# A change to a kernel

A Trainium2 kernel in Tile. Each change is traced through the code before it is run; then its result is given, and at the end why.

## The inputs

From the reference program:

~~~python
D_MODEL = 2048
BATCH = 1
SEQ = 256
DEPTH = 1
MEM_LEN = 256
CONV_WIDTH = 1024
CONV_K = 31
SSM_WIDTH = 1024
SSM_GROUP = 16
SSM_GROUPS = SSM_WIDTH // SSM_GROUP
SSM_STATE = 64
XA_HEADS = 4
XA_HEAD_DIM = D_MODEL // XA_HEADS
D_FF = 5632
FFN_K = 3
EPS = 1e-6
DT_MIN = 1e-3
DT_MAX = 1e-1
IN_COLS = 2 * CONV_WIDTH + SSM_WIDTH + 2 * D_MODEL
kernel_name = "griffin_gated_conformer_s5_hybrid"
_drawn_inputs = setup_inputs
def setup_inputs(seed: int = 0) -> dict:
    key = jax.random.key(seed)
    ks = iter(jax.random.split(key, 40))
    def nrm(shape, scale):
        return jax.random.normal(next(ks), shape, jnp.float32) * scale
    def gain(shape):
        return 1.0 + nrm(shape, 0.02)
    L = DEPTH
    n = jnp.arange(SSM_STATE, dtype=jnp.float32)
    a_re = -0.5 + nrm((L, SSM_GROUPS, SSM_STATE), 0.01)
    a_im = math.pi * n[None, None, :] + nrm((L, SSM_GROUPS, SSM_STATE), 0.01)
    log_dt = jax.random.uniform(next(ks), (L, SSM_GROUPS), jnp.float32,
                                math.log(DT_MIN), math.log(DT_MAX))
    return {
        "x": nrm((BATCH, SEQ, D_MODEL), 1.0),
        "mem": nrm((BATCH, MEM_LEN, D_MODEL), 1.0),
        "mix_norm_g": gain((L, D_MODEL)),
        "w_in": nrm((L, D_MODEL, IN_COLS), D_MODEL ** -0.5),
        "conv_dw_w": nrm((L, CONV_K, CONV_WIDTH), CONV_K ** -0.5),
        "conv_dw_b": nrm((L, CONV_WIDTH), 0.02),
        "conv_ln_g": gain((L, CONV_WIDTH)),
        "conv_ln_b": nrm((L, CONV_WIDTH), 0.02),
        "conv_w_pw": nrm((L, CONV_WIDTH, D_MODEL), CONV_WIDTH ** -0.5),
        "ssm_a_re": a_re,
        "ssm_a_im": a_im,
        "ssm_log_dt": log_dt,
        "ssm_b_re": nrm((L, SSM_GROUPS, SSM_STATE, SSM_GROUP), (2 * SSM_GROUP) ** -0.5),
        "ssm_b_im": nrm((L, SSM_GROUPS, SSM_STATE, SSM_GROUP), (2 * SSM_GROUP) ** -0.5),
        "ssm_c_re": nrm((L, SSM_GROUPS, SSM_GROUP, SSM_STATE), SSM_STATE ** -0.5),
        "ssm_c_im": nrm((L, SSM_GROUPS, SSM_GROUP, SSM_STATE), SSM_STATE ** -0.5),
        "ssm_d": nrm((L, SSM_WIDTH), 1.0),
        "ssm_w_glu": nrm((L, SSM_WIDTH, 2 * D_MODEL), SSM_WIDTH ** -0.5),
        "w_out": nrm((L, D_MODEL, D_MODEL), D_MODEL ** -0.5),
        "xa_norm_g": gain((L, D_MODEL)),
        "mem_norm_g": gain((L, D_MODEL)),
        "xa_w_q": nrm((L, D_MODEL, D_MODEL), D_MODEL ** -0.5),
        "xa_w_kv": nrm((L, D_MODEL, 2 * D_MODEL), D_MODEL ** -0.5),
        "xa_w_o": nrm((L, D_MODEL, D_MODEL), D_MODEL ** -0.5),
        "ffn_norm_g": gain((L, D_MODEL)),
        "ffn_w_up": nrm((L, D_MODEL, 2 * D_FF), D_MODEL ** -0.5),
        "ffn_dw_w": nrm((L, FFN_K, 2 * D_FF), FFN_K ** -0.5),
        "ffn_w_down": nrm((L, D_FF, D_MODEL), D_FF ** -0.5),
        "final_norm_g": gain((D_MODEL,)),
    }
def setup_inputs(seed=0):
    import zlib
    import numpy as np
    out = dict(_drawn_inputs(seed))
    spreads = {}
    factors = {'mix_norm_g': 5.92,
     'conv_dw_b': 4.057,
     'conv_ln_g': 6.924,
     'conv_ln_b': 8.0,
     'ssm_a_re': 8.0,
     'ssm_a_im': 3.495,
     'ssm_log_dt': 3.572,
     'ssm_b_re': 4.967,
     'ssm_b_im': 4.943,
     'ssm_c_re': 4.972,
     'ssm_c_im': 4.917,
     'xa_norm_g': 8.0,
     'mem_norm_g': 8.0,
     'ffn_norm_g': 3.976,
     'final_norm_g': 2.733}
    for name, (base, spread) in spreads.items():
        noise = np.random.default_rng([zlib.crc32(name.encode()), seed]).standard_normal(out[name].shape)
        drawn = base * np.exp(spread * noise) if base else spread * noise
        out[name] = __import__('jax').numpy.asarray(drawn.astype(out[name].dtype))
    for name, factor in factors.items():
        out[name] = (out[name] * factor).astype(out[name].dtype)
    return out
~~~

## The kernel

This version passes the check below.

~~~python
import math
from contextlib import ExitStack
import concourse.bass as bass
import concourse.tile as tile
from concourse import mybir
from concourse._compat import with_exitstack
F32 = mybir.dt.float32
F32R = mybir.dt.float32r
AF = mybir.ActivationFunctionType
ALU = mybir.AluOpType
AX = mybir.AxisListType
PSUM = bass.MemoryType.PSUM
DRAM = bass.MemoryType.DRAM
D = 2048
T = 256
EPS = 1e-6
MAGIC = 12582912.0
TWO_PI = 6.2831850
C1 = 6.28125
C2 = 0.0019353071795864769
PAIRS = (range(0, 6), range(6, 11))
XSCALE = 1.0 / math.sqrt(512.0)
PC = {}
_o = 0
for _n, _w in (("mix_g", 16), ("xa_g", 16), ("mem_g", 16), ("ffn_g", 16), ("fin_g", 16),
               ("cdw", 248), ("cdb", 8), ("lng", 8), ("lnb", 8), ("sd", 8),
               ("a_re", 32), ("a_im", 32), ("ldt", 32), ("fdw", 264)):
    PC[_n] = (_o, _o + _w)
    _o += _w
PCOLS = _o
CCOLS = 128 + 128 + 64
class Body:
    AHEAD = 2
    RAW = 3
    ROOM = 1.5
    def __init__(self, ctx, tc, i, out):
        self.ctx, self.tc, self.i, self.out = ctx, tc, i, out
        nc = self.nc = tc.nc
        self.const = ctx.enter_context(tc.tile_pool(name="const", bufs=1))
        self.wp = ctx.enter_context(tc.tile_pool(name="wp", bufs=1))
        self.xa = ctx.enter_context(tc.tile_pool(name="xa", bufs=1))
        self.sp = ctx.enter_context(tc.tile_pool(name="sp", bufs=1))
        self.mmp = ctx.enter_context(tc.tile_pool(name="mmp", bufs=2, space=PSUM))
        self.axp = ctx.enter_context(tc.tile_pool(name="axp", bufs=4, space=PSUM))
        self.dp = ctx.enter_context(tc.tile_pool(name="dp", bufs=1, space=DRAM))
        self.bg, self.later = [], []
        self.slot = self.loaded = self.prepped = 0
        self.raws, self.split = {}, {}
        self.spare = 0.0
        self.n = 0
        self.plan = self.order()
    def order(self):
        o = []
        def g(w, blocks, kqs):
            o.extend((w, nb, kq) for nb in blocks for kq in kqs)
        k4, k2 = range(4), range(2)
        g("w_in", (4, 5, 2, 0, 3, 1, *range(6, 14)), k4)
        g("xa_w_kv", range(8), k4)
        g("conv_w_pw", range(4), k2)
        for b in range(4):
            g("ssm_w_glu", (4 + b, b), k2)
        g("w_out", range(4), k4)
        g("xa_w_q", range(4), k4)
        g("xa_w_o", (0, 1), range(3))
        g("xa_w_o", (0, 1), (3,))
        g("xa_w_o", (2, 3), k4)
        for pairs in PAIRS:
            for q in pairs:
                g("ffn_w_up", (q, 11 + q), k4)
            g("ffn_w_down", range(4), pairs)
        return o
    def nm(self, s):
        self.n += 1
        return f"{s}_{self.n}"
    def st(self, shape=(128, 4, 256), dt=F32, tag="st", bufs=3):
        return self.sp.tile(list(shape), dt, tag=tag, name=self.nm(tag), bufs=bufs)
    def xc(self):
        return self.st(tag="xc", bufs=2)
    def aux(self):
        return self.axp.tile([128, 512], F32, tag="aux", name=self.nm("aux"))
    def par(self, name, j=0, n=1):
        a = PC[name][0] + j
        return self.prm[:, a:a + n]
    def setup(self):
        nc = self.nc
        self.cst = self.const.tile([128, CCOLS], F32, name="cst")
        self.prm = self.const.tile([128, PCOLS], F32, name="prm")
        self.col = self.const.tile([128, 4], F32, name="col")
        self.ident = self.cst[:, 0:128]
        self.ones = self.cst[:, 128:256]
        self.tv = self.cst[:, 256:320]
        nc.vector.memset(self.col[:, 0:1], EPS)
        nc.vector.memset(self.col[:, 1:2], math.pi / 2)
        self.epsc = self.col[:, 0:1]
        self.hpic = self.col[:, 1:2]
        nc.scalar.activation(self.col[:, 2:3], self.col[:, 0:1], AF.Tanh)
    def defer(self, k, fn, us=0.0):
        self.later.append((self.slot + k, us, fn))
    def spread(self, gen, cost, until):
        self.bg.append([gen, cost, until, 0.0, 0])
        return gen
    def step(self, b):
        try:
            c = next(b[0])
            if c < 0:
                b[4] = self.slot - c
                return 0.0
            b[1] -= c
            b[3] -= c
            return c
        except StopIteration:
            self.bg.remove(b)
            return 0.0
    def pump(self):
        self.spare = min(self.spare, 0.0) + self.ROOM
        for x in [x for x in self.later if x[0] <= self.slot]:
            self.later.remove(x)
            self.spare -= x[1]
            x[2]()
        for b in list(self.bg):
            b[3] += max(b[1], 0.5) / max(1, b[2] - self.slot)
        for b in list(self.bg):
            while b in self.bg and b[3] > 0 and b[4] <= self.slot and self.spare > 0:
                self.spare -= self.step(b)
        self.slot += 1
    def drain(self, g):
        for b in list(self.bg):
            if b[0] is g:
                while b in self.bg:
                    self.step(b)
    def load(self, n):
        while self.loaded < min(n, len(self.plan)):
            w, nb, kq = self.plan[self.loaded]
            raw = self.wp.tile([128, 4, 512], F32, tag="raw", name=self.nm("raw"), bufs=self.RAW)
            if self.loaded == 0:
                for h in range(2):
                    self.nc.sync.dma_start(out=raw[:, 2 * h:2 * h + 2, :], in_=self.i[w][nb, kq][:, 2 * h:2 * h + 2, :])
            else:
                self.nc.sync.dma_start(out=raw, in_=self.i[w][nb, kq])
            self.raws[self.loaded] = raw
            self.loaded += 1
    def prep(self, upto):
        nc = self.nc
        while self.prepped <= upto and self.prepped < 2 * len(self.plan):
            s = self.prepped
            i, h = divmod(s, 2)
            if h == 0:
                self.load(i + self.RAW)
            hi, lo = (self.wp.tile([128, 2, 512], F32R, tag=t, name=self.nm(t), bufs=self.AHEAD + 1) for t in ("hi", "lo"))
            src = self.raws[i][:, 2 * h:2 * h + 2, :]
            nc.scalar.copy(hi, src)
            nc.vector.tensor_sub(lo, src, hi.bitcast(F32))
            self.split[s] = hi, lo
            if h == 1:
                del self.raws[i]
            self.prepped += 1
    def piece(self, w, nb, kq):
        for h in range(2):
            assert self.plan[self.slot // 2] == (w, nb, kq) and self.slot % 2 == h
            self.prep(self.slot + self.AHEAD)
            hi, lo = self.split.pop(self.slot)
            for k in range(2):
                yield 2 * h + k, hi[:, k, :], lo[:, k, :]
            self.pump()
    def mm_piece(self, ps, w, nb, kq, xh, xl, first, last):
        nc = self.nc
        for kt, wh, wl in self.piece(w, nb, kq):
            for ct in range(4):
                o = ps[:, ct // 2, (ct % 2) * 256:(ct % 2) * 256 + 256]
                c = slice(ct * 128, ct * 128 + 128)
                st = first and kt == 0 and ct % 2 == 0
                nc.tensor.matmul(o, wh[:, c], xh[:, kt, :], start=st, stop=False, skip_group_check=True)
                nc.tensor.matmul(o, wh[:, c], xl[:, kt, :], start=False, stop=False, skip_group_check=True)
            for ct in range(4):
                o = ps[:, ct // 2, (ct % 2) * 256:(ct % 2) * 256 + 256]
                c = slice(ct * 128, ct * 128 + 128)
                nc.tensor.matmul(o, wl[:, c], xh[:, kt, :], start=False, stop=last and kt == 3, skip_group_check=True)
    def mm_tile(self):
        return self.mmp.tile([128, 2, 512], F32, tag="mm", name=self.nm("mm"))
    def gemm(self, w, nb, xs, kqs=None, after=None):
        ps = self.mm_tile()
        kqs = list(range(len(xs))) if kqs is None else kqs
        for n, kq in enumerate(kqs):
            self.mm_piece(ps, w, nb, kq, xs[n][0], xs[n][1], n == 0, n == len(kqs) - 1)
            if after is not None:
                after(n)
        return ps.rearrange("p a (b t) -> p (a b) t", b=2)
    def gemm_tok(self, w, nb, xs):
        nc = self.nc
        ps = self.mm_tile()
        for n, (xh, xl) in enumerate(xs):
            for kt, wh, wl in self.piece(w, nb, n):
                for mt in range(2):
                    m = slice(mt * 128, mt * 128 + 128)
                    st = n == 0 and kt == 0
                    nc.tensor.matmul(ps[:, mt, :], xh[:, kt, m], wh, start=st, stop=False)
                    nc.tensor.matmul(ps[:, mt, :], xl[:, kt, m], wh, start=False, stop=False)
                for mt in range(2):
                    m = slice(mt * 128, mt * 128 + 128)
                    nc.tensor.matmul(ps[:, mt, :], xh[:, kt, m], wl, start=False, stop=n == len(xs) - 1 and kt == 3)
        return ps
    def split_tiles(self, pool, tag, c, bufs=1):
        return tuple(pool.tile([128, 4, 256], F32R, tag=f"{tag}{x}{c}", name=self.nm(tag + x), bufs=bufs)
                     for x in "hl")
    def norm_split(self, src, gname, c, hi, lo):
        nc = self.nc
        for j in range(4):
            nc.scalar.activation(hi[:, j, :], src[:, j, :], AF.Copy, scale=self.par(gname, 4 * c + j))
        for j in range(4):
            nc.vector.scalar_tensor_tensor(out=lo[:, j, :], in0=src[:, j, :], scalar=self.par(gname, 4 * c + j),
                                           in1=hi[:, j, :].bitcast(F32), op0=ALU.mult, op1=ALU.subtract)
        self.spare -= 1.6
    def plain_split(self, src, hi, lo):
        self.nc.scalar.copy(hi, src)
        self.nc.vector.tensor_sub(lo, src, hi.bitcast(F32))
        self.spare -= 1.1
    def sq_acc(self, src, acc, first):
        nc = self.nc
        if first:
            nc.scalar.activation(acc, src, AF.Square)
        else:
            sq = self.st()
            nc.scalar.activation(sq, src, AF.Square)
            self.defer(1, lambda: nc.vector.tensor_add(acc, acc, sq), 1.1)
    def acc_tile(self):
        return self.sp.tile([128, 4, 256], F32, tag="acc", name=self.nm("acc"), bufs=1)
    def rs_tile(self):
        return self.sp.tile([128, 256], F32, tag="rs", name=self.nm("rs"), bufs=3)
    def fold(self, acc):
        nc = self.nc
        nc.vector.tensor_add(acc[:, 0:2, :], acc[:, 0:2, :], acc[:, 2:4, :])
        nc.vector.tensor_add(acc[:, 0, :], acc[:, 0, :], acc[:, 1, :])
        return acc[:, 0, :]
    def colsum(self, s):
        ps = self.aux()
        self.nc.tensor.matmul(ps[:, 0:256], self.ones, s, start=True, stop=True)
        return ps[:, 0:256]
    def root(self, ps, n, rs):
        nc = self.nc
        sd = self.rs_tile()
        nc.scalar.activation(sd, ps, AF.Sqrt, scale=1.0 / n, bias=self.epsc)
        nc.vector.reciprocal(rs, sd)
    def rs_later(self, acc, n, at):
        rs = self.rs_tile()
        box = []
        self.defer(at[0], lambda: self.fold(acc), 1.0)
        self.defer(at[1], lambda: box.append(self.colsum(acc[:, 0, :])))
        self.defer(at[2], lambda: self.root(box[0], n, rs), 1.7)
        return rs
    def bc4(self, rs):
        return rs.unsqueeze(1).to_broadcast([128, 4, 256])
    def scaled(self, out, ps, rs):
        self.nc.vector.tensor_tensor(out=out, in0=ps, in1=self.bc4(rs), op=ALU.mult)
        self.spare -= 1.2
    def store(self, dst, src, k=1):
        self.defer(k, lambda: self.nc.sync.dma_start(out=dst, in_=src))
    def ssm_prep(self, P):
        nc, par = self.nc, self.par
        v = nc.vector
        W = P.tile([128, 32, 32], F32, tag="co", name="ssw", bufs=1)
        k = [0]
        def new():
            k[0] += 1
            return W[:, k[0] - 1, :]
        def new4():
            k[0] += 4
            return W[:, k[0] - 4:k[0], :]
        ar, dt, va, th, f, t0, t1 = (new() for _ in range(7))
        ai = par("a_im", 0, 32)
        nc.scalar.activation(dt, par("ldt", 0, 32), AF.Exp)
        v.tensor_scalar(ar, par("a_re", 0, 32), -1e-4, None, ALU.min)
        yield -1
        v.tensor_mul(va, dt, ar)
        v.tensor_mul(th, dt, ai)
        v.tensor_scalar(t0, th, 1.0 / (2 * math.pi), MAGIC, ALU.mult, ALU.add)
        v.tensor_scalar(t0, t0, MAGIC, None, ALU.subtract)
        v.scalar_tensor_tensor(out=t1, in0=t0, scalar=-C1, in1=th, op0=ALU.mult, op1=ALU.add)
        v.scalar_tensor_tensor(out=t1, in0=t0, scalar=-C2, in1=t1, op0=ALU.mult, op1=ALU.add)
        v.tensor_scalar(f, t1, 1.0 / (2 * math.pi), None, ALU.mult)
        yield 0.8
        fk = P.tile([128, 4, 32], F32, name="fk")
        mg = P.tile([128, 4, 32], F32, name="mg")
        vk, rk = new4(), new4()
        for q in range(4):
            v.tensor_scalar(fk[:, q, :], f, float(q + 1), None, ALU.mult)
            v.tensor_scalar(vk[:, q, :], va, float(q + 1), None, ALU.mult)
        v.tensor_scalar(rk, fk, MAGIC, MAGIC, ALU.add, ALU.subtract)
        v.tensor_sub(fk, fk, rk)
        yield 1.0
        yield -1
        th2, sh = new(), new()
        sn, cs = new4(), new4()
        nc.scalar.activation(mg, vk, AF.Exp)
        nc.scalar.activation(th2, va, AF.Tanh, scale=0.5)
        nc.scalar.activation(sh, fk[:, 0, :], AF.Sin, scale=TWO_PI / 2)
        nc.scalar.activation(sn, fk, AF.Sin, scale=TWO_PI)
        nc.scalar.activation(cs, fk, AF.Abs)
        nc.scalar.activation(cs, cs, AF.Sin, scale=-TWO_PI, bias=self.hpic)
        yield -2
        v.tensor_mul(sn, sn, mg)
        v.tensor_mul(cs, cs, mg)
        self.r4, self.f4 = mg[:, 3, :], fk[:, 3, :]
        nr, den, zr, zi = (new() for _ in range(4))
        v.tensor_scalar(t0, th2, -1.0, 1.0, ALU.mult, ALU.add)
        v.reciprocal(t0, t0)
        v.tensor_mul(t0, t0, th2)
        v.tensor_mul(t1, sh, sh)
        v.tensor_mul(t1, t1, mg[:, 0, :])
        v.tensor_sub(nr, t0, t1)
        v.tensor_scalar(nr, nr, 2.0, None, ALU.mult)
        yield 1.3
        ni = sn[:, 0, :]
        v.tensor_mul(den, ar, ar)
        v.tensor_mul(t0, ai, ai)
        v.tensor_add(den, den, t0)
        v.reciprocal(den, den)
        v.tensor_mul(t0, nr, ar)
        v.tensor_mul(t1, ni, ai)
        v.tensor_add(t0, t0, t1)
        v.tensor_mul(zr, t0, den)
        v.tensor_mul(t0, ni, ar)
        v.tensor_mul(t1, nr, ai)
        v.tensor_sub(t0, t0, t1)
        v.tensor_mul(zi, t0, den)
        yield 1.5
        self.apr, self.api, self.apn = (P.tile([128, 32, 3], F32, name=x) for x in ("apr", "api", "apn"))
        self.zpr, self.zpi = (P.tile([128, 32, 5], F32, name=x) for x in ("zpr", "zpi"))
        for q in range(3):
            v.tensor_copy(self.apr[:, :, 2 - q], cs[:, q, :])
            v.tensor_copy(self.api[:, :, 2 - q], sn[:, q, :])
        v.tensor_scalar(self.apn, self.api, -1.0, None, ALU.mult)
        v.tensor_copy(self.zpr[:, :, 0], zr)
        v.tensor_copy(self.zpi[:, :, 0], zi)
        yield 1.0
        for q in range(4):
            a, b = cs[:, q, :], sn[:, q, :]
            v.tensor_mul(t0, zr, a)
            v.tensor_mul(t1, zi, b)
            v.tensor_sub(self.zpr[:, :, q + 1], t0, t1)
            v.tensor_mul(t0, zr, b)
            v.tensor_mul(t1, zi, a)
            v.tensor_add(self.zpi[:, :, q + 1], t0, t1)
            yield 0.7
    def ssm_tiles(self, P):
        nc = self.nc
        self.bp = P.tile([128, 2, 4, 4, 32], F32, name="bp")
        self.ca = [P.tile([128, 2, 4, 5, 32], F32, name=f"ca{x}") for x in range(2)]
        self.tp = [P.tile([128, 4, 4, 32], F32, name=f"tp{x}") for x in range(2)]
        self.xx = P.tile([128, 2, 4, 64], F32, name="xx")
        self.rr = P.tile([128, 4, 64], F32, name="rr")
        for t in [self.bp, self.xx, self.rr] + self.ca + self.tp:
            nc.gpsimd.memset(t, 0.0)
    def ssm(self, P):
        nc = self.nc
        v = nc.vector
        B4 = [128, 4, 64]
        raws, bt = {}, {}
        def load(b):
            raws[b] = P.tile([128, 4, 4, 16], F32, tag="bcraw", name=self.nm("bcraw"), bufs=2)
            nc.sync.dma_start(out=raws[b], in_=self.i["bc"][b])
        def prod(b, pw, x, n):
            m = P.tile([128, 4, 5, 16], F32, tag="cm", name=self.nm("cm"), bufs=2)
            o = m[:, :, 0:n, :]
            v.tensor_tensor(out=o, in0=pw[:, 4 * b:4 * b + 4, :].unsqueeze(3).to_broadcast([128, 4, n, 16]),
                            in1=x.unsqueeze(2).to_broadcast([128, 4, n, 16]), op=ALU.mult)
            return o
        def put(dst, x, y, f):
            for g in range(2):
                h = slice(64 * g, 64 * g + 64)
                f(dst[h, :, :, 16 * g:16 * g + 16], x[h], y[h])
        def setup_b(b):
            br, bi = raws[b][:, 0], raws[b][:, 1]
            for g in range(2):
                h = slice(64 * g, 64 * g + 64)
                nc.scalar.copy(self.bp[h, 0, :, 3, 16 * g:16 * g + 16], br[h])
                nc.scalar.mul(self.bp[h, 1, :, 3, 16 * g:16 * g + 16], bi[h], -1.0)
            put(self.bp[:, 0, :, 0:3], prod(b, self.apr, br, 3), prod(b, self.api, bi, 3), v.tensor_sub)
            yield 1.1
            put(self.bp[:, 1, :, 0:3], prod(b, self.apn, br, 3), prod(b, self.apr, bi, 3), v.tensor_sub)
            yield 1.1
        def setup_c(b):
            cr, ci = raws[b][:, 2], raws[b][:, 3]
            ca = self.ca[b % 2]
            x, y = prod(b, self.zpr, cr, 5), prod(b, self.zpi, ci, 5)
            yield 0.8
            put(ca[:, 0], x, y, v.tensor_sub)
            yield 0.8
            x, y = prod(b, self.zpr, ci, 5), prod(b, self.zpi, cr, 5)
            yield 0.8
            put(ca[:, 1], x, y, v.tensor_add)
            yield 0.8
        def turn_b(b):
            ps = [self.aux() for _ in range(2)]
            for ri in range(2):
                for p in range(4):
                    nc.tensor.transpose(ps[ri][:, p * 128:p * 128 + 128], self.bp[:, ri, p].rearrange("p i c -> p (i c)"), self.ident)
            yield -1
            bt[b] = P.tile([128, 2, 4, 128], F32, tag="bt", name=self.nm("bt"), bufs=1)
            for ri in range(2):
                nc.scalar.copy(bt[b][:, ri], ps[ri].rearrange("p (q s) -> p q s", q=4))
        def direct(b):
            ca, tp = self.ca[b % 2], self.tp[b % 2]
            ps = self.aux()
            for p in range(4):
                for ri in range(2):
                    nc.tensor.matmul(ps[:, p * 32:p * 32 + 32], self.bp[:, ri, p].rearrange("p i c -> p (i c)"),
                                     ca[:, ri, p, 0, :], start=ri == 0, stop=ri == 1)
            yield -1
            gs = P.tile([128, 4, 32], F32, tag="gs", name=self.nm("gs"), bufs=2)
            nc.scalar.copy(gs, ps[:, 0:128].rearrange("p (q c) -> p q c", q=4))
            yield -1
            for j in range(4):
                nc.sync.dma_start(out=tp[0:32 * (j + 1), :, j, :], in_=gs[32 * (3 - j):128, :, :])
        load(0)
        load(1)
        yield -3
        yield from setup_b(0)
        yield from setup_c(0)
        yield -1
        yield from turn_b(0)
        yield from direct(0)
        for b in range(8):
            p4 = slice(4 * b, 4 * b + 4)
            nxt = b + 1 < 8
            ph, rd = (P.tile(B4, F32, tag=t, name=self.nm(t), bufs=1) for t in ("ph", "rd"))
            sn, cs = (P.tile(B4, F32, tag=t, name=self.nm(t), bufs=1) for t in ("tsn", "tcs"))
            v.tensor_tensor(out=ph, in0=self.tv.unsqueeze(1).to_broadcast(B4),
                            in1=self.f4[:, p4].unsqueeze(2).to_broadcast(B4), op=ALU.mult)
            v.tensor_scalar(rd, ph, MAGIC, MAGIC, ALU.add, ALU.subtract)
            v.tensor_sub(ph, ph, rd)
            yield 0.9
            if nxt:
                yield from setup_b(b + 1)
            nc.scalar.activation(sn, ph, AF.Sin, scale=TWO_PI)
            nc.scalar.activation(rd, ph, AF.Abs)
            nc.scalar.activation(cs, rd, AF.Sin, scale=-TWO_PI, bias=self.hpic)
            nc.scalar.copy(self.rr[:, :, 1:64], self.r4[:, p4].unsqueeze(2).to_broadcast([128, 4, 63]))
            bu = self.aux()
            for ri in range(2):
                for p in range(4):
                    o = ri * 256 + p * 64
                    nc.tensor.matmul(bu[:, o:o + 64], bt[b][:, ri, p, :], self.up[:, 4 * b + p, :], start=True, stop=True)
            yield -2
            bu2 = bu.rearrange("p (r t) -> p r t", r=2)
            csb = cs.rearrange("p q t -> p (q t)").unsqueeze(1).to_broadcast([128, 2, 256])
            snb = sn.rearrange("p q t -> p (q t)").unsqueeze(1).to_broadcast([128, 2, 256])
            t1, t2, bb, ww = (P.tile([128, 2, 256], F32, tag=t, name=self.nm(t), bufs=1) for t in ("t1", "t2", "bb", "ww"))
            v.tensor_mul(t1, bu2, csb)
            v.tensor_mul(t2, bu2, snb)
            yield 1.3
            v.tensor_sub(bb[:, 0], t1[:, 0], t2[:, 1])
            v.tensor_add(bb[:, 1], t1[:, 1], t2[:, 0])
            yield 0.7
            rf = self.rr.rearrange("p q t -> p (q t)")
            for ri in range(2):
                v.tensor_tensor_scan(ww[:, ri], rf, bb[:, ri], 0.0, ALU.mult, ALU.add)
            yield 1.2
            if nxt:
                yield from turn_b(b + 1)
            v.tensor_mul(t1, ww, csb)
            v.tensor_mul(t2, ww, snb)
            yield 1.2
            q4 = lambda x: x.rearrange("p (q t) -> p q t", q=4)[:, :, 0:63]
            v.tensor_add(self.xx[:, 0, :, 1:64], q4(t1[:, 0]), q4(t2[:, 1]))
            v.tensor_sub(self.xx[:, 1, :, 1:64], q4(t1[:, 1]), q4(t2[:, 0]))
            yield 0.7
            if nxt:
                yield from setup_c(b + 1)
            else:
                yield -1
            ca, tp = self.ca[b % 2], self.tp[b % 2]
            yps = self.aux()
            for p in range(4):
                o = yps[:, p * 64:p * 64 + 64]
                nc.tensor.matmul(o, tp[:, p].rearrange("p j c -> p (j c)"), self.up[:, 4 * b + p, :], start=True, stop=False)
                for ri in range(2):
                    nc.tensor.matmul(o, ca[:, ri, p, 1:5, :].rearrange("p j c -> p (j c)"), self.xx[:, ri, p, :], start=False, stop=ri == 1)
            yield -1
            ys = P.tile(B4, F32, tag="ys", name=self.nm("ys"), bufs=2)
            nc.scalar.copy(ys, yps[:, 0:256].rearrange("p (q t) -> p q t", q=4))
            yield -1
            for j in range(4):
                nc.sync.dma_start(out=self.yd[b, :, j, :].rearrange("(q c) t -> c q t", q=4), in_=ys[32 * j:32 * j + 32])
            if nxt:
                yield from direct(b + 1)
                if b + 2 < 8:
                    load(b + 2)
    def gelu(self, P):
        nc = self.nc
        gh = P.tile([128, 8, 256], F32R, tag="h", name="gh", bufs=1)
        gl = P.tile([128, 8, 256], F32R, tag="co", name="gl", bufs=1)
        self.gs = [(gh[:, 4 * c:4 * c + 4, :], gl[:, 4 * c:4 * c + 4, :]) for c in range(2)]
        for c in range(2):
            u, y = self.xc(), self.xc()
            nc.sync.dma_start(out=u, in_=self.ud[512 * c:512 * c + 512].rearrange("(k p) i t -> p k (i t)", p=128))
            nc.sync.dma_start(out=y, in_=self.yd[4 * c:4 * c + 4].rearrange("k p i t -> p k (i t)"))
            yield -2
            for k in range(4):
                nc.vector.scalar_tensor_tensor(out=y[:, k, :], in0=u[:, k, :], scalar=self.par("sd", 4 * c + k), in1=y[:, k, :],
                                               op0=ALU.mult, op1=ALU.add)
            yield 1.6
            for k in range(4):
                nc.scalar.activation(u[:, k, :].rearrange("p (t i) -> p i t", i=4),
                                     y[:, k, :].rearrange("p (i t) -> p i t", i=4), AF.Gelu_apprx_tanh)
            nc.scalar.copy(self.gs[c][0], u)
            yield -1
            nc.vector.tensor_sub(self.gs[c][1], u, self.gs[c][0].bitcast(F32))
            yield 1.2
    def conv(self, P):
        nc = self.nc
        v = nc.vector
        co = P.tile([128, 8, 256], F32, tag="co", name="co", bufs=1)
        for k in range(8):
            for j in range(31):
                w = self.cw[:, k * 31 + j:k * 31 + j + 1]
                if j == 0:
                    v.tensor_scalar(co[:, k, :], self.h[:, k, 0:256], w, self.par("cdb", k), ALU.mult, ALU.add)
                else:
                    v.scalar_tensor_tensor(out=co[:, k, :], in0=self.h[:, k, j:j + 256], scalar=w, in1=co[:, k, :],
                                           op0=ALU.mult, op1=ALU.add)
                yield 0.4
        t = self.st()
        v.tensor_add(t, co[:, 0:4, :], co[:, 4:8, :])
        yield 1.1
        s = self.fold(t)
        yield 1.0
        yield -1
        ps = self.colsum(s)
        yield -1
        mb = self.rs_tile()
        nc.scalar.mul(mb, ps, 1.0 / 1024)
        yield -1
        sq = []
        for c in range(2):
            x = co[:, 4 * c:4 * c + 4, :]
            v.tensor_sub(x, x, self.bc4(mb))
            yield 1.1
            yield -1
            sq.append(self.st())
            nc.scalar.activation(sq[c], x, AF.Square)
        yield -1
        v.tensor_add(sq[0], sq[0], sq[1])
        yield 1.1
        s = self.fold(sq[0])
        yield 1.0
        yield -1
        ps = self.colsum(s)
        yield -1
        rs = self.rs_tile()
        self.root(ps, 1024, rs)
        yield 1.7
        ch = P.tile([128, 8, 256], F32R, tag="ch", name="ch", bufs=1)
        cl = P.tile([128, 8, 256], F32R, tag="cl", name="cl", bufs=1)
        self.cs = [(ch[:, 4 * c:4 * c + 4, :], cl[:, 4 * c:4 * c + 4, :]) for c in range(2)]
        for c in range(2):
            x = co[:, 4 * c:4 * c + 4, :]
            v.tensor_mul(x, x, self.bc4(rs))
            yield 1.1
            t = self.st()
            for k in range(4):
                nc.scalar.activation(t[:, k, :], x[:, k, :], AF.Silu, scale=self.par("lng", 4 * c + k),
                                     bias=self.par("lnb", 4 * c + k))
            nc.scalar.copy(self.cs[c][0], t)
            yield -1
            v.tensor_sub(self.cs[c][1], t, self.cs[c][0].bitcast(F32))
            yield 1.1
    def mix(self):
        nc, i = self.nc, self.i
        v = nc.vector
        with self.tc.tile_pool(name="p1", bufs=1) as P:
            ng = PC["cdw"][0]
            nc.sync.dma_start(out=self.prm[:, 0:ng], in_=i["prm"][:, 0:ng])
            xs, xr = [], []
            acc = self.acc_tile()
            def load_x(c):
                x = self.xc() if c < 2 else self.st()
                nc.sync.dma_start(out=x, in_=i["x"][:, 4 * c:4 * c + 4, :])
                xr.append(x)
            def split_x(c):
                xs.append(self.split_tiles(self.xa, "a", c))
                self.norm_split(xr[c], "mix_g", c, *xs[c])
            load_x(0)
            self.load(1)
            load_x(1)
            self.load(2)
            load_x(2)
            nc.sync.dma_start(out=self.cst, in_=i["cst"])
            load_x(3)
            split_x(0)
            self.prep(1)
            nc.sync.dma_start(out=self.prm[:, ng:], in_=i["prm"][:, ng:])
            self.sq_acc(xr[0], acc, True)
            split_x(1)
            self.ssm_tiles(P)
            h = self.h = P.tile([128, 8, 286], F32, tag="h", name="h", bufs=1)
            nc.gpsimd.memset(h[:, :, 0:30], 0.0)
            def first(n):
                if n == 0:
                    self.sq_acc(xr[1], acc, False)
                    split_x(2)
                if n == 1:
                    self.sq_acc(xr[2], acc, False)
                    split_x(3)
                    self.sq_acc(xr[3], acc, False)
                    self.rs_at = self.rs_later(acc, D, (2, 3, 3))
            self.cw = P.tile([128, 248], F32, name="cw")
            self.up = P.tile([128, 32, 64], F32, name="up")
            ud = self.ud = self.dp.tile([1024, 4, 64], F32, name="ud")
            self.yd = self.dp.tile([8, 128, 4, 64], F32, name="yd")
            rs1 = P.tile([128, 256], F32, name="rs1")
            def put_u(b, ub):
                db = ud[512 * b:512 * b + 512]
                self.store(db.rearrange("(k p) i t -> p k (i t)", p=128), ub)
                for q in range(4):
                    self.store(self.up[32 * q:32 * q + 32, 16 * b:16 * b + 16, :], db[:, q, :].rearrange("(q c) t -> c q t", c=32), 4)
            for b in range(2):
                ps = self.gemm("w_in", 4 + b, xs, range(4), after=first if b == 0 else None)
                if b == 0:
                    v.tensor_copy(rs1, self.rs_at)
                    v.tensor_scalar(self.cw, self.par("cdw", 0, 248), 0.5, None, ALU.mult)
                    prep = self.spread(self.ssm_prep(P), 9.0, 18)
                ub = self.st()
                for k in range(4):
                    v.tensor_tensor(out=ub[:, k, :].rearrange("p (i t) -> p t i", i=4),
                                    in0=ps[:, k, :].rearrange("p (t i) -> p t i", i=4),
                                    in1=rs1.rearrange("p (t i) -> p t i", i=4), op=ALU.mult)
                self.spare -= 1.6
                put_u(b, ub)
            ssm = None
            for b in range(2):
                ps = self.gemm("w_in", 2 + b, xs)
                if b == 0:
                    self.drain(prep)
                    ssm = self.spread(self.ssm(P), 96.0, 176)
                th = self.st()
                self.scaled(th, ps, rs1)
                nc.scalar.activation(th, th, AF.Tanh, scale=0.5)
                ps = self.gemm("w_in", b, xs)
                a = self.st()
                self.scaled(a, ps, rs1)
                v.scalar_tensor_tensor(out=h[:, 4 * b:4 * b + 4, 30:286], in0=th, scalar=1.0, in1=a, op0=ALU.add, op1=ALU.mult)
                self.spare -= 1.1
            conv = self.spread(self.conv(P), 114.0, 166)
            gd = self.dp.tile([8, 128, 1024], F32, name="gd")
            ms, mr = [], []
            def load_m(c):
                mr.append(self.xc())
                nc.sync.dma_start(out=mr[c], in_=i["mem"][:, 4 * c:4 * c + 4, :])
            def split_m(c):
                ms.append(self.split_tiles(self.xa, "a", c))
                self.norm_split(mr[c], "mem_g", c, *ms[c])
                self.sq_acc(mr[c], macc, c == 0)
                if c + 2 < 4:
                    self.defer(1, lambda: load_m(c + 2))
            macc = self.acc_tile()
            for b in range(8):
                if b == 7:
                    load_m(0)
                    load_m(1)
                ps = self.gemm("w_in", 6 + b, xs, after=(lambda n: split_m(n - 1) if n else None) if b == 7 else None)
                g = self.st()
                self.scaled(g, ps, rs1)
                nc.scalar.activation(g, g, AF.Tanh, scale=0.5)
                self.store(gd[b], g.rearrange("p k t -> p (k t)"))
            self.kd = self.dp.tile([4, 128, 1024], F32, name="kd")
            self.vd = self.dp.tile([4, 128, 1024], F32, name="vd")
            rsc = P.tile([128, 4], F32, name="rsc")
            box = []
            def mem_cols():
                pc = self.aux()
                for mt in range(2):
                    nc.tensor.matmul(pc[:, 2 * mt:2 * mt + 2], macc[:, 0, mt * 128:mt * 128 + 128], self.ones[:, 0:2], start=True, stop=True)
                box.append(pc)
            def mem_root():
                nc.scalar.activation(rsc, box[0][:, 0:4], AF.Sqrt, scale=1.0 / D, bias=self.epsc)
                v.reciprocal(rsc, rsc)
            def mem_last(n):
                if n == 0:
                    split_m(3)
                    box2.append(self.rs_later(macc, D, (2, 3, 4)))
                    self.defer(3, mem_cols)
                    self.defer(4, mem_root)
            box2 = []
            for b in range(4):
                ps = self.gemm("xa_w_kv", b, ms, range(4), after=mem_last if b == 0 else None)
                t = self.st()
                self.scaled(t, ps, box2[0])
                self.store(self.kd[b], t.rearrange("p k t -> p (k t)"))
            for b in range(4):
                ps = self.gemm_tok("xa_w_kv", 4 + b, ms)
                t = self.st([128, 2, 512])
                for mt in range(2):
                    nc.scalar.activation(t[:, mt, :], ps[:, mt, :], AF.Copy, scale=rsc[:, 2 * mt:2 * mt + 1])
                self.store(self.vd[b], t.rearrange("p k t -> p (k t)"))
            self.drain(conv)
            gelu = self.spread(self.gelu(P), 6.0, 190)
            def load_g(b):
                g = P.tile([128, 4, 256], F32, tag="gt", name=self.nm("gt"), bufs=1)
                nc.sync.dma_start(out=g, in_=gd[b].rearrange("p (k t) -> p k t", k=4))
                return g
            ts = []
            g = load_g(0)
            for b in range(4):
                ps = self.gemm("conv_w_pw", b, self.cs)
                t = self.xa.tile([128, 4, 256], F32, tag=f"al{b}", name=self.nm("t1"), bufs=1)
                v.scalar_tensor_tensor(out=t, in0=g, scalar=1.0, in1=ps, op0=ALU.add, op1=ALU.mult)
                self.spare -= 1.2
                ts.append(t)
                g = load_g(b + 1)
            self.drain(ssm)
            self.drain(gelu)
            self.m = []
            for b in range(4):
                ps = self.gemm("ssm_w_glu", 4 + b, self.gs)
                tg = self.st()
                nc.scalar.activation(tg, ps, AF.Tanh, scale=0.5)
                ps = self.gemm("ssm_w_glu", b, self.gs)
                v.scalar_tensor_tensor(out=tg, in0=tg, scalar=1.0, in1=ps, op0=ALU.add, op1=ALU.mult)
                v.scalar_tensor_tensor(out=tg, in0=g, scalar=1.0, in1=tg, op0=ALU.add, op1=ALU.mult)
                v.scalar_tensor_tensor(out=tg, in0=ts[b], scalar=2.0, in1=tg, op0=ALU.mult, op1=ALU.add)
                self.spare -= 3.5
                if b < 3:
                    g = load_g(5 + b)
                hl = self.split_tiles(self.xa, "a", b)
                self.plain_split(tg, *hl)
                self.m.append(hl)
    def resid(self, b, gname, acc, hl):
        x = self.res[:, 4 * b:4 * b + 4, :]
        if hl is not None:
            self.norm_split(x, gname, b, *hl)
        self.sq_acc(x, acc, b == 0)
    def attend(self, A, xs, rs):
        nc = self.nc
        v = nc.vector
        kv, qs, sm, os_, pts, pvs = {}, {}, {}, {}, {}, {}
        def t4(tag, dt=F32R, shape=(128, 4, 256), bufs=2):
            return A.tile(list(shape), dt, tag=tag, name=self.nm(tag), bufs=bufs)
        def load(h):
            k = self.xc()
            nc.sync.dma_start(out=k, in_=self.kd[h].rearrange("p (k t) -> p k t", k=4))
            kv[h] = t4("kh"), t4("kl")
            self.defer(2, lambda: self.plain_split(k, *kv[h]))
        def loadv(h):
            x = self.xc()
            nc.sync.dma_start(out=x, in_=self.vd[h].rearrange("p (k t) -> p k t", k=4))
            hl = t4("vh", bufs=1), t4("vl", bufs=1)
            self.defer(2, lambda: self.plain_split(x, *hl))
            kv[h] += tuple(y.rearrange("p a t -> p (a t)").rearrange("p (m n) -> p m n", m=2) for y in hl)
        def query(h, after=None):
            ps = self.gemm("xa_w_q", h, xs, after=after)
            q = self.st()
            self.scaled(q, ps, rs)
            qs[h] = t4("qh"), t4("ql")
            self.plain_split(q, *qs[h])
        def score(h):
            kh, kl = kv[h][:2]
            qh, ql = qs[h]
            ps = self.aux()
            for tt in range(2):
                s = slice(tt * 128, tt * 128 + 128)
                for kt in range(4):
                    o = ps[:, tt * 256:tt * 256 + 256]
                    nc.tensor.matmul(o, qh[:, kt, s], kh[:, kt, :], start=kt == 0 and tt == 0, stop=False, skip_group_check=True)
                    nc.tensor.matmul(o, qh[:, kt, s], kl[:, kt, :], start=False, stop=False, skip_group_check=True)
                    nc.tensor.matmul(o, ql[:, kt, s], kh[:, kt, :], start=False, stop=kt == 3, skip_group_check=True)
            sm[h] = ps
        def soft1(h):
            ps = sm[h]
            c = A.tile([128, 8], F32, tag="cc", name=self.nm("cc"), bufs=2)
            v.tensor_reduce(c[:, 0:2], ps.rearrange("p (a m) -> p a m", a=2), AX.X, ALU.max)
            v.tensor_scalar(c[:, 2:4], c[:, 0:2], -XSCALE, None, ALU.mult)
            p = t4("p", F32, (128, 2, 256), 1)
            for tt in range(2):
                nc.scalar.activation(p[:, tt, :], ps[:, tt * 256:tt * 256 + 256], AF.Exp, scale=XSCALE,
                                     bias=c[:, 2 + tt:3 + tt], accum_out=c[:, 4 + tt:5 + tt])
            sm[h] = p, c
        def soft2(h):
            p, c = sm[h]
            v.reciprocal(c[:, 6:8], c[:, 4:6])
            for tt in range(2):
                v.tensor_scalar(p[:, tt, :], p[:, tt, :], c[:, 6 + tt:7 + tt], None, ALU.mult)
        def turn(h):
            pt = pts[h] = self.aux()
            for mt in range(2):
                for tt in range(2):
                    o = mt * 256 + tt * 128
                    nc.tensor.transpose(pt[:, o:o + 128], sm[h][0][:, tt, mt * 128:mt * 128 + 128], self.ident)
        def psplit(h):
            ph, pl = (t4(x, shape=(128, 2, 256), bufs=1) for x in ("pth", "ptl"))
            self.plain_split(pts[h].rearrange("p (a t) -> p a t", a=2), ph, pl)
            pts[h] = ph, pl
        def mixv(h):
            vh, vl = kv[h][2:]
            ph, pl = pts[h]
            pvs[h] = [self.aux(), self.aux()]
            for half in range(2):
                ps = pvs[h][half]
                for hh in range(2):
                    ht = half * 2 + hh
                    s = slice(ht * 128, ht * 128 + 128)
                    o = ps[:, hh * 256:hh * 256 + 256]
                    for mt in range(2):
                        nc.tensor.matmul(o, vh[:, mt, s], ph[:, mt, :], start=mt == 0 and hh == 0, stop=False, skip_group_check=True)
                        nc.tensor.matmul(o, vh[:, mt, s], pl[:, mt, :], start=False, stop=False, skip_group_check=True)
                        nc.tensor.matmul(o, vl[:, mt, s], ph[:, mt, :], start=False, stop=mt == 1, skip_group_check=True)
        def osplit(h):
            os_[h] = self.split_tiles(self.xa, "a", h)
            for half in range(2):
                self.plain_split(pvs[h][half].rearrange("p (a t) -> p a t", a=2), os_[h][0][:, 2 * half:2 * half + 2, :],
                                 os_[h][1][:, 2 * half:2 * half + 2, :])
        def head(h, at):
            self.defer(1, lambda: loadv(h))
            for k, fn, us in zip(at, (score, soft1, soft2, turn, psplit, mixv, osplit), (0, 0.8, 0.6, 0, 0, 0, 0)):
                self.defer(k, lambda fn=fn: fn(h), us)
        w = "xa_w_o"
        pss = {}
        def outp(b, kq):
            if kq == 0:
                pss[b] = self.mm_tile()
            self.mm_piece(pss[b], w, b, kq, os_[kq][0], os_[kq][1], kq == 0, kq == 3)
            if kq == 3:
                done(b, pss[b].rearrange("p a (b t) -> p (a b) t", b=2))
        acc = self.acc_tile()
        xs2 = []
        def done(b, ps):
            x = self.res[:, 4 * b:4 * b + 4, :]
            v.tensor_add(x, ps, x)
            self.spare -= 1.2
            hl = self.split_tiles(self.xb, "b", b)
            xs2.append(hl)
            self.resid(b, "ffn_g", acc, hl)
        def nxt(h):
            def f(n):
                if n == 1:
                    load(h)
            return f
        slow = (2, 4, 5, 6, 7, 8, 10)
        load(0)
        for h in range(4):
            query(h, nxt(h + 1) if h < 3 else None)
            head(h, slow if h < 3 else (1, 2, 3, 4, 5, 7, 8))
        for b in (0, 1):
            for k in range(3):
                outp(b, k)
        outp(0, 3)
        outp(1, 3)
        for b in (2, 3):
            for k in range(4):
                outp(b, k)
        return xs2, self.rs_later(acc, D, (2, 3, 4))
    def ffn(self, F, xs, rs):
        nc = self.nc
        v = nc.vector
        buf = [[F.tile([128, 4, 258], F32, name=f"up{a}{b}") for b in range(2)] for a in range(2)]
        for a in buf:
            for t in a:
                nc.gpsimd.memset(t[:, :, 0:2], 0.0)
        def taps(c, u, s, q, ks):
            for k in ks:
                for tap in (1, 2):
                    v.scalar_tensor_tensor(out=c[:, k, :], in0=u[:, k, tap:tap + 256], scalar=self.par("fdw", (44 * s + 4 * q + k) * 3 + tap),
                                           in1=c[:, k, :], op0=ALU.mult, op1=ALU.add)
        def gate(cv, hl):
            v.tensor_mul(cv[1], cv[0], cv[1])
            self.plain_split(cv[1], *hl)
        acc = self.acc_tile()
        for pairs in PAIRS:
            act = []
            for q in pairs:
                cv = []
                for s in range(2):
                    ps = self.gemm("ffn_w_up", 11 * s + q, xs)
                    u = buf[s][q % 2]
                    self.scaled(u[:, :, 2:258], ps, rs)
                    c = F.tile([128, 4, 256], F32, tag=f"cv{s}", name=self.nm("cv"), bufs=2)
                    for k in range(4):
                        nc.scalar.activation(c[:, k, :], u[:, k, 0:256], AF.Copy, scale=self.par("fdw", (44 * s + 4 * q + k) * 3))
                    self.defer(1, lambda c=c, u=u, s=s, q=q: taps(c, u, s, q, (0, 1)), 1.6)
                    self.defer(2, lambda c=c, u=u, s=s, q=q: taps(c, u, s, q, (2, 3)), 1.6)
                    cv.append(c)
                n = len(act)
                hl = self.split_tiles(self.xa, "a", n) if n < 4 else self.split_tiles(F, "f", n)
                self.defer(3, lambda c=cv[0]: nc.scalar.activation(c, c, AF.Silu))
                self.defer(4, lambda cv=cv, hl=hl: gate(cv, hl), 1.2)
                act.append(hl)
            last = pairs[-1] == 10
            for b in range(4):
                ps = self.gemm("ffn_w_down", b, act, list(pairs))
                x = self.res[:, 4 * b:4 * b + 4, :]
                v.tensor_add(x, ps, x)
                self.spare -= 1.2
                if last:
                    self.resid(b, None, acc, None)
                    for k in range(4):
                        nc.scalar.activation(x[:, k, :], x[:, k, :], AF.Copy, scale=self.par("fin_g", 4 * b + k))
        while self.later:
            self.slot += 1
            self.pump()
        s = self.fold(acc)
        rs = self.rs_tile()
        self.root(self.colsum(s), D, rs)
        for b in range(4):
            x = self.res[:, 4 * b:4 * b + 4, :]
            v.tensor_mul(x, x, self.bc4(rs))
            nc.sync.dma_start(out=self.out[:, 4 * b:4 * b + 4, :], in_=x)
    def run(self):
        with self.tc.manual_schedule():
            self.whole()
    def whole(self):
        nc, i = self.nc, self.i
        v = nc.vector
        self.setup()
        self.mix()
        with self.tc.tile_pool(name="p2", bufs=1) as P2:
            self.res = P2.tile([128, 16, 256], F32, name="res")
            self.xb = P2
            acc = self.acc_tile()
            xs = []
            for b in range(4):
                x0 = self.xc()
                nc.sync.dma_start(out=x0, in_=i["x"][:, 4 * b:4 * b + 4, :])
                ps = self.gemm("w_out", b, self.m)
                x = self.res[:, 4 * b:4 * b + 4, :]
                v.scalar_tensor_tensor(out=x, in0=ps, scalar=0.25, in1=x0, op0=ALU.mult, op1=ALU.add)
                self.spare -= 1.2
                hl = self.split_tiles(P2, "b", b)
                self.resid(b, "xa_g", acc, hl)
                xs.append(hl)
            rs = self.rs_later(acc, D, (2, 3, 4))
            with self.tc.tile_pool(name="pa", bufs=1) as A:
                xs, rs = self.attend(A, xs, rs)
            with self.tc.tile_pool(name="pf", bufs=1) as F:
                self.ffn(F, xs, rs)
@with_exitstack
def trunk_kernel(ctx: ExitStack, tc: tile.TileContext, ins, out):
    Body(ctx, tc, ins, out).run()
def _pieces(w):
    import numpy as np
    k, n = w.shape
    return np.ascontiguousarray(w.reshape(k // 512, 4, 128, n // 512, 512).transpose(3, 0, 2, 1, 4))
def _cols(a):
    a = a.reshape(-1, a.shape[-1])
    return a.reshape(a.shape[0], -1, 128).transpose(2, 1, 0).reshape(128, -1)
def _layout(inputs):
    import numpy as np
    z = {k: np.asarray(v) for k, v in inputs.items()}
    d = {}
    for k in ("w_in", "conv_w_pw", "ssm_w_glu", "w_out", "xa_w_q", "xa_w_kv", "xa_w_o", "ffn_w_up", "ffn_w_down"):
        d[k] = _pieces(z[k][0])
    for k in ("x", "mem"):
        d[k] = np.ascontiguousarray(z[k][0].T.reshape(16, 128, 256).transpose(1, 0, 2))
    def pairs(a):
        return a.reshape(32, 128).T
    ldt = np.repeat(z["ssm_log_dt"][0][:, None], 64, axis=1)
    d["prm"] = np.ascontiguousarray(np.concatenate([
        _cols(z["mix_norm_g"]), _cols(z["xa_norm_g"]), _cols(z["mem_norm_g"]), _cols(z["ffn_norm_g"]), _cols(z["final_norm_g"][None]),
        _cols(z["conv_dw_w"][0]), _cols(z["conv_dw_b"]), _cols(z["conv_ln_g"]), _cols(z["conv_ln_b"]), _cols(z["ssm_d"]),
        pairs(z["ssm_a_re"][0]), pairs(z["ssm_a_im"][0]), pairs(ldt), _cols(z["ffn_dw_w"][0])], axis=1))
    bc = []
    for k in ("ssm_b_re", "ssm_b_im", "ssm_c_re", "ssm_c_im"):
        a = z[k][0]
        if k[4] == "c":
            a = a.transpose(0, 2, 1)
        bc.append(a.reshape(8, 4, 128, 16))
    d["bc"] = np.ascontiguousarray(np.stack(bc).transpose(1, 3, 0, 2, 4))
    cst = np.zeros((128, CCOLS), np.float32)
    cst[:, 0:128] = np.eye(128)
    cst[:, 128:256] = 1.0
    cst[:, 256:320] = np.arange(64) - 32
    d["cst"] = cst
    return d
def kernel(**inputs):
    import numpy as np
    import concourse.bacc as bacc
    from concourse.bass_utils import run_bass_kernel_spmd
    d = _layout(inputs)
    nc = bacc.Bacc("TRN2", target_bir_lowering=False, num_devices=1)
    arrays, ins = {}, {}
    for k, a in d.items():
        arrays[f"in_{k}_dram"] = a
        ins[k] = nc.dram_tensor(f"in_{k}_dram", a.shape, mybir.dt.from_np(a.dtype), kind="ExternalInput").ap()
    out = nc.dram_tensor("out_dram", (128, 16, 256), F32, kind="ExternalOutput").ap()
    with tile.TileContext(nc) as tc:
        trunk_kernel(tc, ins, out)
    r = run_bass_kernel_spmd(nc, [arrays], core_ids=[0])
    o = r.results[0]["out_dram"]
    return np.ascontiguousarray(o.transpose(2, 1, 0).reshape(1, 256, 2048))
~~~

## The check

Each version is built for the chip and then run in the instruction-level simulator with its race detector on. The run must end, and the outputs must be finite and agree with the reference within bounds. A version can fail by a data race, a semaphore race, a deadlock, NaN or inf, wrong values, a read of memory that it has not written, or a refusal by the build. The simulator fills memory that was never written with NaN and refuses most reads of bytes that still belong to an earlier tile. Tile gives a tile its slot at its first write; tiles of one tag take their slots in the order in which the code first writes them, while other ready work may be reordered; a deadlock over slots is found when the kernel is built.

## Change 1, to the kernel above

~~~diff
--- before.py
+++ after.py
@@ -32,7 +32,7 @@
 class Body:
     AHEAD = 2
     RAW = 3
-    ROOM = 1.5
+    ROOM = 1.9
     def __init__(self, ctx, tc, i, out):
         self.ctx, self.tc, self.i, self.out = ctx, tc, i, out
         nc = self.nc = tc.nc
@@ -119,7 +119,7 @@
             x[2]()
         for b in list(self.bg):
             b[3] += max(b[1], 0.5) / max(1, b[2] - self.slot)
-        for b in list(self.bg):
+        for b in sorted(self.bg, key=lambda b: b[2]):
             while b in self.bg and b[3] > 0 and b[4] <= self.slot and self.spare > 0:
                 self.spare -= self.step(b)
         self.slot += 1
@@ -481,6 +481,7 @@
             yield -1
             for j in range(4):
                 nc.sync.dma_start(out=self.yd[b, :, j, :].rearrange("(q c) t -> c q t", q=4), in_=ys[32 * j:32 * j + 32])
+            self.ys_done = b + 1
             if nxt:
                 yield from direct(b + 1)
                 if b + 2 < 8:
@@ -491,6 +492,8 @@
         gl = P.tile([128, 8, 256], F32R, tag="co", name="gl", bufs=1)
         self.gs = [(gh[:, 4 * c:4 * c + 4, :], gl[:, 4 * c:4 * c + 4, :]) for c in range(2)]
         for c in range(2):
+            while self.ys_done < 4 * c + 4:
+                yield -1
             u, y = self.xc(), self.xc()
             nc.sync.dma_start(out=u, in_=self.ud[512 * c:512 * c + 512].rearrange("(k p) i t -> p k (i t)", p=128))
             nc.sync.dma_start(out=y, in_=self.yd[4 * c:4 * c + 4].rearrange("k p i t -> p k (i t)"))
@@ -640,7 +643,7 @@
                 self.scaled(a, ps, rs1)
                 v.scalar_tensor_tensor(out=h[:, 4 * b:4 * b + 4, 30:286], in0=th, scalar=1.0, in1=a, op0=ALU.add, op1=ALU.mult)
                 self.spare -= 1.1
-            conv = self.spread(self.conv(P), 114.0, 166)
+            conv = self.spread(self.conv(P), 114.0, 150)
             gd = self.dp.tile([8, 128, 1024], F32, name="gd")
             ms, mr = [], []
             def load_m(c):
~~~

### Trace

1. Hunks in order.
 - `ROOM` 1.5 to 1.9: budget per slot for background generators.
 - `pump` steps generators in order of `b[2]` (deadline) instead of insertion order.
 - `ssm` sets `self.ys_done = b + 1` after the four `yd` DMAs of block b.
 - `gelu` yields -1 until `ys_done >= 4*c + 4`, ahead of `u, y` (tag `xc`, 2 bufs).
 - `conv` deadline 166 to 150: moves uses of `st` (3), `rs` (3), `aux` (4 banks), `co`, `ch`, `cl`.

2. Slot arithmetic. A piece takes two slots. The 14 `w_in` blocks take 8 slots each (0 to 111), `xa_w_kv` 112 to 175, `conv_w_pw` 176 to 191, `ssm_w_glu` 192 to 223. `ssm` is spread at slot 24, `conv` at 48, `gelu` at 176.

3. Does sorting damage the list? `sorted` makes a copy, and `while b in self.bg` guards removed entries. `prep` (18) is alone until `self.drain(prep)`; then `ssm` (176) and `conv` (150), with conv first; then `gelu` (190) after ssm. All gating of `later` is outside the budget, so `rs_later` with (2, 3, 3), set at slot 4, still finishes at slot 7, before `v.tensor_copy(rs1, self.rs_at)` at 8.

4. Pace. conv accrues 114/102 = 1.12 a slot and ssm 96/152 = 0.63, with foreground costs near 0.15, against 1.9. The 248 taps cost 99.2, so conv's tail starts near slot 137 and ends shortly after 150. `b[3] > 0` stops it running far ahead. At slot 112 it has spent about 72, still in its taps.

5. `st` in the tail: can four be live, so that a first write waits on a release behind it on a queue? The first `t` is live alone until `colsum`. Then `sq[0]` and `sq[1]` are both live until `v.tensor_add(sq[0], sq[0], sq[1])`. The foreground writes one `t` at 136, 144, 152 and stores it by `self.store(..., k=1)`, one pump later. That is 2 + 1 = 3, equal to the buffers. The silu `t` tiles follow one at a time. The extra `sq` tiles of `split_m` come in slots 106 to 113, long before. No cycle.

6. `rs` tag, three slots. `box2[0]` is live from about 116 to the last K block's `scaled` at 144. conv adds `mb`, dead after the second subtraction, then `rs` and `sd` of `root`. The most is `box2[0]` + `rs` + `sd` = 3. The foreground `sd` near 116 precedes conv's tail. It closes.

7. `aux`, four banks. `turn_b` holds two across `yield -1`; `bu`, `yps` and `direct` hold one, at other times. conv's `colsum` adds one: 3. Foreground use (`mem_cols` and the column sum) falls near 115 to 118, where conv holds none: 2 + 2 = 4. It fits.

8. `co` and `h`. conv's `co` follows `ssw`, whose last accesses precede `self.drain(prep)`. `gh` and `gl` reuse `h` and `co` only after `self.drain(conv)`. Finishing conv sooner leaves `ch`/`cl` waiting until 176; they have their own tags.

9. Who sets `ys_done` before gelu reads it? `__init__` does not. gelu's first step is at slot 176 or later. ssm has had 152 slots, with about 0.6 a slot left after conv and more once conv ends near 150, so several blocks are done, and block 0 alone suffices for the attribute. Block 0 costs about 12 units past a start-up near 6. No AttributeError arises.

10. Can the guard spin for ever? In `pump`, `yield -1` sets `b[4] = self.slot + 1`, ending that generator's turn. In `drain`, gelu is stepped repeatedly, but `self.drain(ssm)` comes first and leaves `ys_done` = 8, so both tests (4, 8) are false. For c = 0, `ys_done` = 4 means blocks 0 to 3 have issued their writes to `yd`, exactly `yd[0:4]`; for c = 1, blocks 4 to 7. The DRAM tile's dependency orders the read behind those writes. The Trainium skill (DMA page) says DMAs are not ordered by queue, only by a completion wait; Tile places that wait.

11. `xc` under gelu: `load_m` tiles die by about 114, and the next foreground `xc` is `x0` after slot 224, past `self.drain(gelu)`. Within gelu, pair c = 1 is written after pair c = 0's last read. ssm's `bcraw`, `bt`, `cm` tags are used by ssm alone, so their order is its own.

12. ssm's inputs: `self.up` stores are deferred 4 from slots 8 and 16, so they are issued by 20, before ssm exists. Arithmetic is unchanged everywhere.

13. Weighing: only issue order moves, and the guard closes an early read of `yd`. The riskiest access is conv's earlier `sq` pair beside the K/V `st` tiles, closed by the one-slot `self.store` and three buffers. A pass is expected; the residual doubt is slot pressure.

Verdict before the run: it passes the check (chance of passing: 90 in 100).

### Result

The version passed the check.

## Why change 1 passed

A near version produced NaN or inf:

~~~text
NonfiniteError: yd_153 has 32768 nan elements, 25%
~~~

From that version to this one:

~~~diff
--- before.py
+++ after.py
@@ -482,4 +482,5 @@
             for j in range(4):
                 nc.sync.dma_start(out=self.yd[b, :, j, :].rearrange("(q c) t -> c q t", q=4), in_=ys[32 * j:32 * j + 32])
+            self.ys_done = b + 1
             if nxt:
                 yield from direct(b + 1)
@@ -492,4 +493,6 @@
         self.gs = [(gh[:, 4 * c:4 * c + 4, :], gl[:, 4 * c:4 * c + 4, :]) for c in range(2)]
         for c in range(2):
+            while self.ys_done < 4 * c + 4:
+                yield -1
             u, y = self.xc(), self.xc()
             nc.sync.dma_start(out=u, in_=self.ud[512 * c:512 * c + 512].rearrange("(k p) i t -> p k (i t)", p=128))
~~~

The easiest break is `gelu` issuing `self.yd[4 * c:4 * c + 4]` before `ssm` has issued the writes of those four blocks. Both are generators that `pump` steps a little per slot, and from slot 176 they are in `self.bg` together, while `self.drain(ssm)` comes only after `conv_w_pw`, at slot 192. Tile orders a read only behind writes already in the program, so a write issued later cannot feed it. That rule is read from the code's issue order and agrees with the message.

Now `self.ys_done = b + 1` follows the four `yd` DMAs of block b, and `while self.ys_done < 4 * c + 4: yield -1` holds the read until 4 or 8 blocks are issued. The wait ends, because `self.drain(ssm)` leaves the count at 8 before `self.drain(gelu)`.

The near version lacks exactly these lines and reported `yd_153 has 32768 nan elements, 25%`. One block is 128 × 4 × 64 = 32768 elements and a read takes four, so one block of the four was unwritten, likely block 7 in the read for c = 1; the message does not name it. The kernel before the change has the same unguarded read; only pacing protected it there: `ROOM`, the deadlines and `ssm` ahead of `conv` and `gelu` in `self.bg`.

On a chip. No chip run of this version is shown, and a pass in the simulator leaves that open.

The trace in hindsight. The forecast was right. Step 10 decided it: the count reaches 4 or 8 only after the matching writes are issued, and the loop ends because `ssm` is drained first. Step 5 is false where it says the `split_m` squares "come in slots 106 to 113": `split_m(1)`, `split_m(2)` and `split_m(3)` write them at slots 110, 112 and 114. They still precede conv's tail, near 137. Step 9's block counts by slot 176 were an estimate from pacing, not stepped out. The result settles the closing doubt about slot pressure in `st`, `rs` and `aux` for the build, and that `ys_done` exists before its first read.

To carry over. When a change repaces generators that interleave at build time, check that each read of a DRAM tile is issued after the writes it needs by an explicit count or drain, not by deadlines and budget, and that the count can still reach its target when the reader is drained.
